# A change to a kernel

A Trainium2 kernel in raw Bass. Each change is traced through the code before it is run; then its result is given, and at the end why.

## The inputs

From the reference program:

~~~python
D_MODEL = 1024
BATCH = 1
SEQ = 1024
DEPTH = 2
GRID_W = 64
CTX_LEN = 256
MLA_HEADS = 8
MLA_NOPE = 64
MLA_ROPE = 32
MLA_V = 64
MLA_QK = MLA_NOPE + MLA_ROPE
MLA_WIDTH = MLA_HEADS * MLA_V
Q_RANK = 256
KV_RANK = 128
SC_WIDTH = 256
SC_K = 3
CF_WIDTH = 256
CF_K = 31
D_MIX = MLA_WIDTH + SC_WIDTH + CF_WIDTH
IN_SPLITS = (Q_RANK, KV_RANK, MLA_ROPE, MLA_WIDTH, SC_WIDTH, SC_WIDTH, SC_WIDTH, SC_WIDTH, 2 * CF_WIDTH, CF_WIDTH)
D_IN = Q_RANK + KV_RANK + MLA_ROPE + MLA_WIDTH + 4 * SC_WIDTH + 3 * CF_WIDTH
ROPE_THETA = 10000.0
Q_BLOCK = 128
EPS = 1e-6
LN_EPS = 1e-5
DEPTH_2 = 1
N_BRANCH = 3
BRANCH_WIDTH = 512
SSM_HEADS = 8
SSM_HEAD_DIM = 64
SSM_INNER = 512
SSM_GROUPS = 2
SSM_STATE = 128
SSM_CONV = 4
SSD_CHUNK = 128
SSM_XBC = SSM_INNER + 2 * SSM_GROUPS * SSM_STATE
SB_HEADS = 4
SB_HEAD_DIM = 128
SB_INNER = 512
SB_BLOCK = 128
GDN_HEADS = 4
GDN_HEAD_DIM = 128
GDN_INNER = 512
GDN_CONV = 4
GDN_CHUNK = 64
MOE_GROUPS = 4
EXPERTS_PER_GROUP = 8
N_EXPERTS = 32
def setup_inputs(seed=0):
    out = dict(first_inputs(seed))
    for name, value in second_inputs(seed + 1).items():
        if name != "x":
            out[name + "_2"] = value
    return out
def setup_inputs(seed=0):
    import zlib
    import numpy as np
    out = dict(_drawn_inputs(seed))
    spreads = {}
    factors = {'ctx': 4.997,
     'q_norm_w': 8.0,
     'kv_norm_w': 8.0,
     'q_head_norm_w': 8.0,
     'k_head_norm_w': 8.0,
     'cf_conv_b': 7.451,
     'cf_ln_w': 8.0,
     'cf_ln_b': 8.0,
     'cf_pw_b': 7.261,
     'b_ada_2': 3.131,
     'norm_mix_2': 8.0,
     'norm_ffn_2': 6.846,
     'ssm_conv_b_2': 33.77,
     'ssm_d_2': 64.0,
     'ssm_norm_2': 8.0,
     'sb_q_norm_2': 8.0,
     'sb_k_norm_2': 8.0,
     'gdn_a_log_2': 2.676,
     'gdn_norm_2': 8.0,
     'b_group_2': 25.211,
     'b_router_2': 8.0}
    for name, (base, spread) in spreads.items():
        noise = np.random.default_rng([zlib.crc32(name.encode()), seed]).standard_normal(out[name].shape)
        drawn = base * np.exp(spread * noise) if base else spread * noise
        out[name] = jnp.asarray(drawn.astype(out[name].dtype))
    for name, factor in factors.items():
        out[name] = (out[name] * factor).astype(out[name].dtype)
    return out
~~~

## The kernel

This version passes the check below. Parts that the changes do not touch are left out, as marked.

~~~python
from contextlib import ExitStack, contextmanager
import numpy as np
import concourse.bass as bass
from concourse import mybir
ALU = mybir.AluOpType
ACT = mybir.ActivationFunctionType
AX = mybir.AxisListType
F32 = mybir.dt.float32
F32R = mybir.dt.float32r
P = 128
D = 1024
DK = D // P
SEQ = 1024
CTX = 256
T1 = CTX + SEQ
# ... lines 16 to 37 left out
def sbuf(nc, name, shape, dtype):
    return nc.sbuf_tensor(f"{name}_{nc.next_id()}", shape, dtype)
@contextmanager
def sbuf_views(nc, name, shape):
    with sbuf(nc, name, shape, F32) as plain:
        size = 4 * int(np.prod(shape[1:]))
        yield plain, nc.alloc_sbuf_tensor_at(f"{name}_r{nc.next_id()}", shape, F32R, offset=nc.sbuf_base - size)
# ... lines 45 to 47 left out
def stage(nc, names):
    with ExitStack() as es:
        sems = {n: es.enter_context(nc.semaphore(n)) for n in names.split()}
# ... lines 51 to 53 left out
        for first in runs:
# ... lines 55 to 57 left out
            nc.sync.sem_clear(range(first, end))
# ... lines 59 to 107 left out
def load_vectors(nc, k, a):
    rows, tiles = vector_rows(a)
    k.at = {name: (tile, row) for name, tile, row, _, _, _, _ in rows}
    with ExitStack() as es, stage(nc, "cleared mats_in rows_in turned copied") as s, nc.Block() as block:
        raw = es.enter_context(sbuf(nc, "vector_rows", [P, 4, P], F32))
        ps = es.enter_context(psum(nc, "vector_turned", [P, 4, P], F32))
# ... lines 114 to 118 left out
        def _(sp):
            sp.dma_start(k.mats[:, :, :], a.mats).then_inc(s.mats_in, 16)
            sp.wait_ge(s.cleared, 2)
            for _, tile, row, n, ap, first, width in rows:
                sp.dma_start(raw[row:row + n, tile, first:first + width], ap).then_inc(s.rows_in, 16)
# ... lines 124 to 150 left out
def split_matmul(nc, out, lhs, rhs, start, stop, **kw):
    nc.tensor.matmul(out, lhs[1], rhs[0], start=start, stop=False, **kw)
    nc.tensor.matmul(out, lhs[0], rhs[1], start=False, stop=False, **kw)
    return nc.tensor.matmul(out, lhs[0], rhs[0], start=False, stop=stop, **kw)
def all_ones(k):
    return k.ones[:, :].unsqueeze(1).broadcast_to([P, DK, P])
def split_h(k, j, t0, w):
    return k.x_r[:, j, t0:t0 + w], k.h_r[:, j, t0:t0 + w]
def split_gemm(nc, k, name, parts, blocks, extra=None, after=None):
    nb = len(blocks)
    per = 2 * nb
    names = "w_in0 w_in1 split products evacuated " + (extra[0] if extra else "")
    with ExitStack() as es, stage(nc, names) as s, nc.Block() as block:
        w, rest = es.enter_context(sbuf_views(nc, f"{name}_w", [P, 2, DK, P]))
        hi = es.enter_context(sbuf(nc, f"{name}_hi", [P, 2, DK, P], F32R))
        ps = [es.enter_context(psum(nc, f"{name}_ps{t}", [P, 512], F32)) for t in range(per)]
        w_in = s.all[0:2]
# ... lines 168 to 170 left out
        def _(sp):
            sp.sem_inc(s.products, 2 * per)
            def load(g, slot, part, p, turn):
                for c in range(2):
                    sp.wait_ge(s.products, g * per + (per + (c + 1) * nb))
                    sp.dma_start(w[:, c, :, :], part[1](p)[:, :, c * P:(c + 1) * P]).then_inc(w_in[c], 16)
# ... lines 177 to 180 left out
        def _(pool):
            def split(g, slot, part, p, turn):
                for c in range(2):
                    pool.wait_ge(w_in[c], g * 16 + 16)
                    nc.gpsimd.tensor_tensor(hi[:, c, :, :], w[:, c, :, :], all_ones(k), ALU.mult).then_inc(s.split, 1)
                    pool.wait_ge(s.split, g * 4 + (2 * c + 1))
                    nc.gpsimd.tensor_tensor(rest[:, c, :, :], w[:, c, :, :], hi[:, c, :, :].bitcast(F32), ALU.subtract)\
                        .then_inc(s.split, 1)
            walk(pool, split)
        @block.tensor
        def _(pe):
            def products(g, slot, part, p, turn):
                for c in range(2):
                    pe.wait_ge(s.split, g * 4 + (2 * c + 2))
                    for b in range(nb):
                        t = c * nb + b
                        t0, width, _ = blocks[b]
                        pe.wait_ge(s.evacuated, g * per + (t + 1))
# ... lines 199 to 201 left out
                        last.then_inc(s.products, 1)
            walk(pe, products)
        @block.scalar
        def _(act):
            act.sem_inc(s.evacuated, per)
            def evacuate(g, slot, part, p, turn):
                if len(part) > 3:
                    part[3](act, s, g)
                for c in range(2):
                    for b in range(nb):
                        t = c * nb + b
                        act.wait_ge(s.products, g * per + (2 * per + t + 1))
# ... lines 214 to 217 left out
def gemm(nc, k, name, parts, rhs, widths, dk=DK, extra=None, slots=2):
    nb = len(widths)
    per = 2 * nb
    names = " ".join(f"w_in{i}" for i in range(slots)) + " products evacuated " + (extra[0] if extra else "")
    with ExitStack() as es, stage(nc, names) as s, nc.Block() as block:
        w = es.enter_context(sbuf(nc, f"{name}_w", [P, slots, dk, 256], F32))
        ps = [es.enter_context(psum(nc, f"{name}_ps{t}", [P, 512], F32)) for t in range(per)]
        w_in = s.all[0:slots]
# ... lines 226 to 228 left out
        def _(sp):
            sp.sem_inc(s.products, slots * per)
            def load(g, slot, part, p, turn):
                sp.wait_ge(s.products, (g + 1) * per)
                sp.dma_start(w[:, slot, :, :], part[1](p)).then_inc(w_in[slot], 16)
            walk(sp, load)
        @block.tensor
        def _(pe):
            def products(g, slot, part, p, turn):
                pe.wait_ge(w_in[slot], turn * 16 + 16)
                for c in range(2):
                    for b in range(nb):
                        t = c * nb + b
                        pe.wait_ge(s.evacuated, g * per + (t + 1))
# ... lines 243 to 245 left out
                        last.then_inc(s.products, 1)
            walk(pe, products)
        @block.scalar
        def _(act):
            act.sem_inc(s.evacuated, per)
            def evacuate(g, slot, part, p, turn):
                if len(part) > 3:
                    part[3](act, s, g)
                for c in range(2):
                    for b in range(nb):
                        t = c * nb + b
                        act.wait_ge(s.products, g * per + (slots * per + t + 1))
# ... lines 258 to 261 left out
def cols_of(w, first, pair):
    return w.rearrange("(k p) n -> p k n", p=P)[:, :, bass.ds(pair * 256 + first, 256)]
# ... lines 264 to 289 left out
def rms_modulate(nc, k, blocks, factor, mod, shift_at, kept=None):
    src, dst = k.x, k.h
    names = "kept0 kept1 kept2 squared summed logged root_ready scaled shifted rounded rest"
    with ExitStack() as es, stage(nc, names) as s, nc.Block() as block:
# ... lines 294 to 296 left out
        ps = [es.enter_context(psum(nc, f"rm_ps{i}", [P, 512], F32)) for i in range(2)]
        if kept is not None:
            @block.sync
            def _(sp):
                for i, (t0, w, _) in enumerate(blocks):
                    sp.dma_start(kept[:, :, t0:t0 + w], src[:, :, t0:t0 + w]).then_inc(s.all[i], 16)
# ... lines 303 to 305 left out
        def _(act):
            nc.scalar.preload_act_table_set(LN_EXP)
            def round_block(act, i):
                t0, w, which = blocks[i]
                act.wait_ge(s.all[i], 16)
                for j in range(DK):
                    act.wait_ge(s.scaled, i * DK + j + 1)
                    nc.scalar.activation(k.x_r[:, j, t0:t0 + w], dst[:, j, t0:t0 + w], ACT.Identity,
                                         bias=mod[:, shift_at + j, which:which + 1]).then_inc(s.rounded, 1)
            for i, (t0, w, _) in enumerate(blocks):
                for j in range(DK):
                    n = i * DK + j
                    if n >= 4:
                        act.wait_ge(s.summed, n - 3)
                    nc.scalar.activation(sq[n % 4][:, 0:w], src[:, j, t0:t0 + w], ACT.Square)\
                        .then_inc(s.squared, 1)
                act.wait_ge(s.summed, (i + 1) * DK)
# ... lines 323 to 334 left out
        def _(pe):
            for i, (t0, w, _) in enumerate(blocks):
                if i >= 2:
                    pe.wait_ge(s.logged, i - 1)
                for j in range(DK):
                    n = i * DK + j
                    pe.wait_ge(s.squared, n + 1)
                    nc.tensor.matmul(ps[i % 2][:, 0:w], k.ones[:, :], sq[n % 4][:, 0:w],
                                     start=j == 0, stop=j == DK - 1).then_inc(s.summed, 1)
        @block.vector
        def _(dve):
            def take_rest(i):
                t0, w, which = blocks[i]
                for j in range(DK):
                    dve.wait_ge(s.rounded, i * DK + j + 1)
                    nc.vector.scalar_tensor_tensor(k.h_r[:, j, t0:t0 + w], dst[:, j, t0:t0 + w],
                                                   mod[:, shift_at + j, which:which + 1],
                                                   k.x_r[:, j, t0:t0 + w].bitcast(F32), ALU.add, ALU.subtract)\
                        .then_inc(s.rest, 1)
# ... lines 354 to 376 left out
        ps = [es.enter_context(psum(nc, f"ti_ps{i}", [P, 4, P], F32)) for i in range(4)]
# ... lines 378 to 408 left out
        ps = [es.enter_context(psum(nc, f"to_ps{i}", [P, 4, P], F32)) for i in range(4)]
# ... lines 410 to 441 left out
def short_branch(nc, k, l, blocks, u, sc):
    def program(block, s, walk, prime):
        @block.vector
        def _(dve):
# ... lines 446 to 452 left out
            for c in range(2):
                for t, q, n in segs:
                    o = sc[:, c, t:t + n]
                    for tap in range(SC_K):
                        i = u[:, c, q + PAD - SC_K // 2 + tap:q + PAD - SC_K // 2 + tap + n]
                        wt = col(k, f"sc_w{l}", 2 * tap + c)
# ... lines 459 to 466 left out
def conv_branches(nc, k, l, w_in, cf_pw, blocks, u, sc):
# ... lines 468 to 472 left out
    def place(t):
        return t if t < CTX else t - CTX + GAP
    with ExitStack() as es:
# ... lines 476 to 489 left out
        def long_conv(block, s, walk, prime):
            @block.vector
            def _(dve):
# ... lines 493 to 497 left out
                for tap in range(CF_K):
                    for c in range(2):
                        o = z[:, c, lo:lo + n_out]
                        i = u[:, c, lo + tap:lo + tap + n_out]
                        wt = col(k, f"cf_w{l}", 2 * tap + c)
                        if tap == 0:
                            step(nc.vector.tensor_scalar(o, i, wt, col(k, f"cf_b{l}", c), ALU.mult, ALU.add))
                        else:
                            step(nc.vector.scalar_tensor_tensor(o, i, wt, o, ALU.mult, ALU.add))
        def to_chunks(buf, first, func):
            def evac(p, c, b, ps, slot):
                t0, w, _ = blocks[b]
                at = 2 * p + (first + c)
# ... lines 511 to 514 left out
        split_gemm(nc, k, "gates", [(3, lambda p: cols_of(w_in, C_SC, p), to_chunks(sc, 0, ACT.Copy)),
                              (2, lambda p: cols_of(w_in, C_GA, p), to_chunks(k.y, 0, ACT.Silu)),
                              (1, lambda p: cols_of(w_in, C_GB, p), to_chunks(k.y, 4, ACT.Silu)),
                              (1, lambda p: cols_of(w_in, C_GC, p), to_chunks(k.y, 6, ACT.Silu))],
             blocks, extra=("conv_step", long_conv))
        names = "summed centred squared spread logged root normed affine_done pw_in pointed biased"
        with ExitStack() as es2, stage(nc, names) as s, nc.Block() as block:
# ... lines 522 to 530 left out
            def zb(c, b):
                t0, w, _ = blocks[b]
                return z[:, c, place(t0):place(t0) + w]
# ... lines 534 to 537 left out
            def _(pe):
                for b in range(nb):
                    for c in range(2):
                        last = nc.tensor.matmul(mean[b][:, 0:w_ids[b]], k.ones[:, :], zb(c, b), start=c == 0, stop=c == 1)
                    last.then_inc(s.summed, 1)
# ... lines 543 to 549 left out
                for b in range(nb):
                    pe.wait_ge(s.affine_done, 2 * (b + 1))
                    for m in range(2):
                        n = 2 * b + m
                        if n >= 2:
                            pe.wait_ge(s.biased, n - 1)
# ... lines 556 to 580 left out
            def _(dve):
                for b in range(nb):
                    dve.wait_ge(s.summed, b + 1)
# ... lines 584 to 591 left out
                for b in range(nb):
                    t0, w, _ = blocks[b]
                    for m in range(2):
                        dve.wait_ge(s.pointed, 2 * b + m + 1)
                        y = k.y[:, 6 + m, t0:t0 + w]
                        nc.vector.scalar_tensor_tensor(y, po[m][:, 0:w], col(k, f"pw_b{l}", m), y,
                                                       ALU.add, ALU.mult).then_inc(s.biased, 1)
def latents(nc, k, w_in, cq, ckv, kr, blocks, l, extra):
# ... lines 600 to 607 left out
    split_gemm(nc, k, "latent", [(1, lambda p: cols_of(w_in, C_CQ, p), evac_q),
                           (1, lambda p: cols_of(w_in, C_CKV, p), evac_kv)], blocks, extra)
# ... lines 610 to 613 left out
def norm_groups(nc, k, items):
# ... lines 615 to 618 left out
    with ExitStack() as es, stage(nc, "squared summed logged rooted normed") as s, nc.Block() as block:
# ... lines 620 to 622 left out
        ps = [es.enter_context(psum(nc, f"ng_ps{i}", [P, 512], F32)) for i in range(2)]
        @block.scalar
        def _(act):
            nc.scalar.preload_act_table_set(LN_EXP)
            def squares(i):
                if i >= 2:
                    act.wait_ge(s.summed, i - 1)
# ... lines 630 to 632 left out
            for i, (chunks, scale) in enumerate(items):
# ... lines 634 to 636 left out
                act.wait_ge(s.summed, i + 1)
# ... lines 638 to 646 left out
        def _(pe):
            for i, (chunks, _) in enumerate(items):
# ... lines 649 to 655 left out
                last.then_inc(s.summed, 1)
# ... lines 657 to 663 left out
def attention(nc, k, a, l, last, cq, ckv, kr, ahead):
    scale = float(QK) ** -0.5
    NT = T1 // P
    half_keys = T1 // 2
# ... lines 668 to 691 left out
    def at_h(name, n, dtype=F32):
        return nc.alloc_sbuf_tensor_at(f"{name}_{nc.next_id()}", [P, T1], dtype, offset=k.h_at + 4 * T1 * n)
# ... lines 694 to 700 left out
    whole, hi, rest = {"q": qt, "k": kt}, {"q": q_hi, "k": k_hi}, {"q": q_rest, "k": k_rest}
    w_head = {x: k.vec[:, k.at[f"{x}_head{l}"][0], k.at[f"{x}_head{l}"][1]:k.at[f"{x}_head{l}"][1] + 1] for x in "qk"}
    names = ("k_in sel_in q_in rope_in set_once ident_made kr_made kr_squared kr_step krope_made "
             "v_made v_kept projected squared summed logged rooted rope_step scaled hi_made rest_made "
             "max_scores maxed combined max_row negated scored exped weighed den_logged inverted divided gated "
             "ahead_in0 ahead_in1 added")
    with ExitStack() as es, stage(nc, names) as s, nc.Block() as block:
# ... lines 708 to 714 left out
        krope = sb("krope", [P, T1])
# ... lines 716 to 730 left out
        def _(sp):
# ... lines 732 to 741 left out
            for n, (c, c0) in enumerate(adds):
                if n >= 2:
                    sp.wait_ge(s.added, conds * (n - 1))
                sp.dma_start(wa[n % 2][:, :], w_next[:, c, c0:c0 + AHEAD]).then_inc(ahead_in[n % 2], 16)
        @block.gpsimd
        def _(pool):
            once = Chain(pool, s.set_once)
            one = k.ones[QK:QK + 1, 0:1].broadcast_to([1, T1])
# ... lines 750 to 757 left out
        def _(pe):
# ... lines 759 to 776 left out
            def sum_squares(g, i):
# ... lines 778 to 781 left out
                nc.tensor.matmul(J[0:QK, 3, 0:w], k.ones[0:QK, 0:QK], squares_of(i), start=True, stop=True)\
                    .then_inc(s.summed, 1)
# ... lines 784 to 828 left out
            def score(g, n):
# ... lines 830 to 839 left out
                split_matmul(nc, S[m % 2][:, 0:w], [x[0:QK + 1, keys] for x in K], [x[0:QK + 1, queries] for x in Q],
# ... lines 841 to 873 left out
        def _(act):
            def square(g, i):
# ... lines 876 to 878 left out
                if g:
                    act.wait_ge(s.summed, g * NB)
                if i > first_k + 2:
                    act.wait_ge(s.summed, upto(g, first_k - 1))
                w = made[i][2]
                nc.scalar.activation(squares_of(i)[0:rows, :], J[0:rows, i % 3, 0:w], ACT.Square).then_inc(s.squared, 1)
            def root(g, i):
                r = rs[i % 2][0:QK, 0:made[i][2]]
                act.wait_ge(s.summed, upto(g, i))
# ... lines 888 to 895 left out
            def round_made(g, i):
                kind, t0, w = made[i]
                act.wait_ge(s.scaled, upto(g, i))
                nc.scalar.activation(hi[kind][g % 2][0:QK, t0:t0 + w], whole[kind][g % 2][0:QK, t0:t0 + w], ACT.Copy)\
                    .then_inc(s.hi_made, 1)
            def negate_max(g):
                first = min(q_tiles) * P
                act.wait_ge(s.max_row, g + 1)
                nc.scalar.activation(q_hi[g % 2][QK:QK + 1, first:T1],
                                     J[0:1, 0:3, :].rearrange("p a b -> p (a b)")[:, first:T1],
# ... lines 906 to 967 left out
        def _(dve):
# ... lines 969 to 995 left out
            def take_rest(g, i):
# ... lines 997 to 999 left out
                nc.vector.tensor_tensor(rest[kind][g % 2][0:QK, t], whole[kind][g % 2][0:QK, t],
                                        hi[kind][g % 2][0:QK, t].bitcast(F32), ALU.subtract).then_inc(s.rest_made, 1)
# ... lines 1002 to 1036 left out
            def add_ahead(x):
                n, i = divmod(x, conds)
                c, c0 = adds[n]
                dve.wait_ge(ahead_in[n % 2], 16 * (n // 2 + 1))
                if x:
                    dve.wait_ge(s.added, x)
                total = acc[:, i * cols_next + c0:i * cols_next + c0 + AHEAD]
                nc.vector.scalar_tensor_tensor(total, wa[n % 2][:, :], k.cond[:, c, i:i + 1], total, ALU.mult, ALU.add)\
                    .then_inc(s.added, 1)
            dve.wait_ge(s.rope_in, 16)
            for b, (t0, w, _) in enumerate(ALL_BLOCKS):
                own, other = krope[NOPE:QK, t0:t0 + w], t2[NOPE:QK, 0:w]
                dve.wait_ge(s.kr_squared, b + 1)
                if t0 < CTX:
                    nc.vector.tensor_scalar(own, J[NOPE:QK, b, 0:w], w_head["k"][NOPE:QK, :], None, ALU.mult)\
                        .then_inc(s.krope_made, 1)
                    continue
                x = slice(t0 - CTX, t0 - CTX + w)
                dve.wait_ge(s.krope_made, b)
                nc.vector.scalar_tensor_tensor(own, J[NOPE:QK, b, 0:w], w_head["k"][NOPE:QK, :], table[NOPE:QK, x],
                                               ALU.mult, ALU.mult)
                nc.vector.scalar_tensor_tensor(other, J[QK:P, b, 0:w], w_head["k"][QK:P, :], table[QK:P, x],
                                               ALU.mult, ALU.mult).then_inc(s.kr_step, 1)
                dve.wait_ge(s.kr_step, b)
                nc.vector.tensor_tensor(own, own, other, ALU.add).then_inc(s.krope_made, 1)
            dve.wait_ge(s.krope_made, 3)
            dve.wait_ge(s.set_once, ONCE)
            for n in range(NI):
                prepare(0, n)
            x = 0
            for g in range(HEADS):
                for n in range(NI):
                    if g + 1 < HEADS:
                        prepare(g + 1, n)
                    if n == 1 and g:
                        divide(g - 1, NQ - 1)
                    if n - 1 in done:
                        divide(g, done.index(n - 1))
                    if n in ahead_slots:
                        add_ahead(x)
                        x += 1
            divide(HEADS - 1, NQ - 1)
    return acc, bias_next, chunks_next, conds, mod_next
def project_residual(nc, k, name, w, src, src_r, blocks, mod, gate_at, kept, sums=None):
    nb = len(blocks)
    per = 2 * nb
# ... lines 1083 to 1118 stand in the diff
            if sums:
                for n in range(conds * n_chunks):
# ... lines 1121 to 1137 stand in the diff
                for t in range(per):
                    if t % nb == 0:
# ... lines 1140 to 1146 stand in the diff
            def round_chunks(chunks):
                for j in chunks:
                    nc.scalar.activation(k.h_r[:, j, 0:total], src[:, j, :], ACT.Copy).then_inc(s.rounded, 1)
            round_chunks(range(early))
            for c in range(2):
                act.wait_ge(w_in[c], 16)
                nc.scalar.activation(hi[:, c, :, :], wt[:, c, :, :], ACT.Copy).then_inc(s.w_rounded, 1)
            round_chunks(range(early, DK))
        @block.vector
        def _(dve):
            def take_rests(chunks):
                for j in chunks:
                    dve.wait_ge(s.rounded, j + 1)
                    nc.vector.tensor_tensor(src_r[:, j, :], src[:, j, :], k.h_r[:, j, 0:total].bitcast(F32),
                                            ALU.subtract).then_inc(s.rest, 1)
            take_rests(range(early))
            for c in range(2):
                dve.wait_ge(s.w_rounded, c + 1)
                nc.vector.tensor_tensor(rest[:, c, :, :], wt[:, c, :, :], hi[:, c, :, :].bitcast(F32), ALU.subtract)\
                    .then_inc(s.w_rest, 1)
            take_rests(range(early, DK))
            if sums:
                dve.wait_ge(s.summed, 1)
                for i in range(2):
                    at = min(i, conds - 1) * n_chunks
# ... lines 1172 to 1178 stand in the diff
                    dve.wait_ge(s.products, g * per + t + 1)
                    n = 2 * g + c
                    x = k.x[:, n, t0:t0 + w_]
                    nc.vector.scalar_tensor_tensor(x, ps[t][:, 0:w_], mod[:, gate_at + n, which:which + 1], x,
                                                   ALU.mult, ALU.add).then_inc(s.added, 1)
def first_block(nc, k, a):
    turn_in(nc, k, k.x, [(a.ctx[0], 0), (a.x[0], CTX)])
    modulation(nc, k, "mod_0", a.w_mod[0], "b_mod0", 3 * DK, k.mods[0], ("c", "c_ctx"))
    with sbuf_views(nc, "branches", [P, DK, T1]) as (k.y, k.y_r):
        for l in range(2):
            first_layer(nc, k, a, l, l == 1)
def first_layer(nc, k, a, l, last):
    mod = k.mods[l]
    if last:
        silu_columns(nc, k, k.cond, ("c_2", "c_2"))
        ahead = (a.w_ada_2[0], "b_ada", 6 * DK, 1, k.mods[2])
    else:
        ahead = (a.w_mod[1], "b_mod1", 3 * DK, 2, k.mods[1])
    with sbuf(nc, f"factor{l}", [P, DK, 2], F32) as factor:
        norm_factors(nc, k, factor, f"norm_w{l}", mod, DK, 2)
        rms_modulate(nc, k, ALL_BLOCKS, factor, mod, 0, k.kept)
    blocks = X_BLOCKS if last else ALL_BLOCKS
    with ExitStack() as es, ExitStack() as conv:
        u = conv.enter_context(nc.sbuf_tensor(f"conv_in{l}", [P, 2, CONV_W + 2 * PAD], F32, side="right"))
        sc = conv.enter_context(nc.sbuf_tensor(f"sc_parts{l}", [P, 6, T1], F32, side="right"))
        conv_branches(nc, k, l, a.w_in[l], a.cf_pw_w[l], blocks, u, sc)
        cq = es.enter_context(sbuf(nc, "cq", [P, 2, T1], F32))
        ckv = es.enter_context(sbuf(nc, "ckv", [P, T1], F32))
        kr = es.enter_context(sbuf(nc, "kr", [ROPE, T1], F32))
        latents(nc, k, a.w_in[l], cq, ckv, kr, ALL_BLOCKS, l, ("sc_step", short_branch(nc, k, l, blocks, u, sc)))
        conv.close()
        sums = attention(nc, k, a, l, last, cq, ckv, kr, ahead)
    project_residual(nc, k, f"out{l}", a.w_out[l], k.y[:, :, blocks[0][0]:T1], k.y_r[:, :, blocks[0][0]:T1],
                     blocks, mod, 2 * DK, k.kept, sums)
I32 = mybir.dt.int32
U32 = mybir.dt.uint32
NT2 = SEQ // P
SSM_HEADS, SSM_HD, SSM_GROUPS = 8, 64, 2
SSM_INNER, SSM_CH = 512, 1024
SB_HEADS, GDN_HEADS = 4, 4
C_Z = 0
C_XBC = C_Z + SSM_INNER
C_DT = C_XBC + SSM_CH
# ... lines 1222 to 1228 left out
SMALL = DECAYS + GDN_HEADS
# ... lines 1230 to 1237 left out
def conv_gemm(nc, k, name, w_in, first, convs, wt, bias, more):
    tile_w, row_w = k.at[wt]
    n_ch = 2 * sum(n for n, _, _ in convs)
    steps = 2 * TAPS
    nb = 2
    per = 2 * nb
    with ExitStack() as es:
# ... lines 1245 to 1250 left out
        for n, buf, chunk0 in convs:
            parts.append((n, lambda p, at=at: cols_of(w_in, first + 256 * at, p), evac, before, (buf, chunk0, at)))
            at += n
        parts += more
        def convolve(block, s, walk, prime):
            @block.vector
            def _(dve):
                prime(dve, s.conv_steps, 2 * steps)
                def pair(g, slot, part, p, turn):
# ... lines 1260 to 1262 left out
                    dve.wait_ge(s.evacuated, (g + 2) * per)
# ... lines 1264 to 1283 left out
                walk(dve, pair)
# ... lines 1285 to 1291 left out
def small_projections(nc, k, a):
    w_in = a.w_in_2[0].rearrange("(k p) n -> p k n", p=P)
    names = "loaded rounded rest wide_made wide_kept products x_step act_step"
    with ExitStack() as es, stage(nc, names) as s, nc.Block() as block:
# ... lines 1296 to 1298 left out
        w_hi, w_rest = (es.enter_context(sbuf(nc, n, [P, DK, SMALL], F32R)) for n in ("small_hi", "small_rest"))
# ... lines 1300 to 1304 left out
        ps = es.enter_context(psum(nc, "small_ps", [P, NT2, SMALL], F32))
        wide_ps = [es.enter_context(psum(nc, f"small_wide{i}", [P, 512], F32)) for i in range(2)]
        @block.sync
        def _(sp):
            loads = [(w[:, :, 0:SSM_HEADS], w_in[:, :, C_DT:C_DT + SSM_HEADS]),
                     (w[:, :, SSM_HEADS:SMALL], w_in[:, :, C_GAB:C_GAB + 2 * GDN_HEADS]),
# ... lines 1311 to 1317 left out
        def _(pe):
            pe.wait_ge(s.rest, 1)
            for b in range(2):
                for j in range(DK):
                    last = split_matmul(nc, wide_ps[b][0:SMALL, :], (w_hi[:, j, :], w_rest[:, j, :]),
# ... lines 1323 to 1327 left out
            last.then_inc(s.products, 1)
        @block.vector
        def _(dve):
            step = Chain(dve, s.x_step)
            dve.wait_ge(s.loaded, 6 * 16)
            dve.wait_ge(s.rounded, 1)
            nc.vector.tensor_tensor(w_rest[:, :, :], w[:, :, :], w_hi[:, :, :].bitcast(F32), ALU.subtract).then_inc(s.rest, 1)
            dve.wait_ge(s.products, 1)
# ... lines 1336 to 1344 left out
        def _(act):
            step = Chain(act, s.act_step)
            act.wait_ge(s.loaded, 6 * 16)
            nc.scalar.activation(w_hi[:, :, :], w[:, :, :], ACT.Copy).then_inc(s.rounded, 1)
# ... lines 1349 to 1357 left out
def delta_prepare(nc, k, v, d):
# ... lines 1359 to 1362 left out
    with ExitStack() as es, stage(nc, names) as s, nc.Block() as block:
# ... lines 1364 to 1455 left out
        def _(dve):
# ... lines 1457 to 1473 left out
            def products(c):
# ... lines 1475 to 1486 left out
                nc.vector.tensor_copy(d.kept[:, 0, c, :], x[:, :, P - 1:P].rearrange("p h o -> p (h o)"))\
                    .then_inc(s.last_kept, 1)
                nc.vector.tensor_copy(d.kept[:, 1, c, :], eg[c % 2][:, :, P - 1:P].rearrange("p h o -> p (h o)"))\
# ... lines 1490 to 1498 left out
            nc.vector.tensor_tensor(d.kept[:, 2, :, :], egc[:, :, :], k.beta[:, :, :], ALU.mult)
            for c in range(NT2):
# ... lines 1501 to 1505 left out
                products(c)
# ... lines 1507 to 1535 left out
def delta_chunks(nc, k, v, d):
    H = GDN_HEADS
    heads = range(H)
    names = ("state_set x_in0 x_in1 ct5_made ct6_made kbg_made kdc_made y_made ys_kept d_made x0_step x1_step w_made wt_kept "
             "v0_made v_made vn_kept s_made state_made sd_made o_made o_kept")
    with ExitStack() as es, stage(nc, names) as s, nc.Block() as block:
# ... lines 1542 to 1544 left out
        ys, wt, vn, kbg, kdc, sd, ct5, ct6 = (per_head(n) for n in ("ys", "wt", "vn", "kbg", "kdc", "sd", "ct5", "ct6"))
# ... lines 1546 to 1548 left out
        x_in = (s.x_in0, s.x_in1)
# ... lines 1550 to 1554 left out
        def _(sp):
            for c in range(NT2):
# ... lines 1557 to 1559 left out
                for image, dst in ((d.image0, x0), (d.image1, x1)):
                    sp.dma_start(dst[c % 2][:, :, :], image[c * H:(c + 1) * H, :].rearrange("h (s t) -> s h t", t=P))\
                        .then_inc(x_in[c % 2], 16)
# ... lines 1563 to 1566 left out
        def _(pe):
            def join32(c):
                pe.wait_ge(x_in[c % 2], 32 * (c // 2 + 1))
# ... lines 1570 to 1605 left out
            def new_values(c):
# ... lines 1607 to 1611 left out
                for h in heads:
                    nc.tensor.matmul(v_ps[c % 2][:, h, :], x1[c % 2][:, h, :], v[:, h, here(c)], start=True, stop=False)
                    m = nc.tensor.matmul(v_ps[c % 2][:, h, :], wt[:, h, :], st[c % 2][:, h, :], start=False, stop=True)
# ... lines 1615 to 1653 left out
        def _(act):
# ... lines 1655 to 1659 left out
            def keep_w(c):
# ... lines 1661 to 1663 left out
                nc.scalar.activation(wt[:, :, :], w_ps[:, :, :], ACT.Copy, scale=-1.0).then_inc(s.wt_kept, 1)
# ... lines 1665 to 1682 left out
        def _(dve):
# ... lines 1684 to 1689 left out
            def keys(c):
# ... lines 1691 to 1693 left out
                nc.vector.tensor_tensor(kbg[:, :, :], k_tok, over_tokens(d.kept[:, 2, c, :], H, P), ALU.mult)\
# ... lines 1695 to 1697 left out
                nc.vector.tensor_tensor(kdc[:, :, :], k_tok, over_tokens(d.kept[:, 0, c, :], H, P), ALU.mult)\
# ... lines 1699 to 1710 left out
            def decay_state(c):
# ... lines 1712 to 1714 left out
                nc.vector.tensor_tensor(sd[:, :, :], st[c % 2][:, :, :], over_tokens(d.kept[:, 1, c, :], H, P), ALU.mult)\
# ... lines 1716 to 1738 left out
def delta_branch(nc, k, a):
    w_in = a.w_in_2[0]
# ... lines 1741 to 1744 left out
    with ExitStack() as es:
# ... lines 1746 to 1748 left out
        conv_gemm(nc, k, "gdn", w_in, C_GQKV, [(4, k.y, 0), (2, v, 0)], "gdn_w", None, [])
# ... lines 1750 to 1752 left out
        with ExitStack() as es2:
            def sb(n, shape):
                return es2.enter_context(sbuf(nc, n, shape, F32))
            d.mt, d.kept = sb("gdn_mt", [P, NT2, H, P]), sb("gdn_kept", [P, 3, NT2, H])
# ... lines 1757 to 1771 left out
def stick_breaking(nc, k, a):
    w_in = a.w_in_2[0].rearrange("(k p) n -> p k n", p=P)
# ... lines 1774 to 1779 left out
    def first(n):
# ... lines 1781 to 1797 left out
    with ExitStack() as es, stage(nc, names) as s, nc.Block() as block:
# ... lines 1799 to 1819 left out
        def w_rest(x):
# ... lines 1821 to 1843 left out
        def _(pool):
            for h in range(H):
                for x in range(2):
                    pool.wait_ge(w_in_sem[x], 16 * (h + 1))
                    nc.gpsimd.tensor_tensor(w_hi(x), w_raw(x), all_ones(k), ALU.mult).then_inc(s.split, 1)
                    pool.wait_ge(s.split, 4 * h + 2 * x + 1)
                    nc.gpsimd.tensor_tensor(w_rest(x), w_raw(x), w_hi(x).bitcast(F32), ALU.subtract).then_inc(s.split, 1)
        @block.tensor
        def _(pe):
# ... lines 1853 to 1861 left out
            def project(p):
                h, i = divmod(p, 4)
                x, b = PIECES[i]
                pe.wait_ge(s.split, 4 * h + 2 * x + 2)
# ... lines 1866 to 1873 left out
            def norm_sum(p):
# ... lines 1875 to 1879 left out
                nc.tensor.matmul(norm_out(p)[:, :], k.ones[:, :], sq[p % 2][:, :], start=True, stop=True).then_inc(s.summed, 1)
            def product(n):
                h, qb, kb = items[n]
                pe.wait_ge(s.normed, 4 * h + (4 if qb or n % per_head == 3 else 3 if n == 2 else 2))
                if n >= 4:
                    pe.wait_ge(s.exped, n - 3)
                c = col0(n)
                nc.tensor.matmul(bank[n % 4][:, c:512], qk[:, h % 2, 1, kb * P:(kb + 1) * P],
                                 qk[:, h % 2, 0, qb * 512 + c:(qb + 1) * 512],
                                 start=True, stop=False, skip_group_check=True).then_inc(s.z_made, 1)
            def sums(n):
                o, c = bank[n % 4], col0(n)
                if diag(n):
                    if n == 0:
                        pe.wait_ge(s.rounded, 2)
# ... lines 1895 to 1938 left out
        def _(act):
# ... lines 1940 to 1943 left out
            nc.scalar.activation(ident_r[:, :], k.ident, ACT.Copy).then_inc(s.rounded, 1)
            act.wait_ge(s.mask_in, 16)
            nc.scalar.activation(mask_r[:, :], mask[:, 1, :], ACT.Copy).then_inc(s.rounded, 1)
# ... lines 1947 to 1949 left out
            def square(p):
                act.wait_ge(s.projected, p + 1)
                if p >= 2:
                    act.wait_ge(s.summed, p - 1)
                nc.scalar.activation(sq[p % 2][:, :], piece_out(p)[:, :], ACT.Square).then_inc(s.squared, 1)
            def root(p):
                act.wait_ge(s.summed, p + 1)
# ... lines 1957 to 2045 left out
def state_inputs(nc, k, a, xbc_rows):
    w_in = a.w_in_2[0]
    n_conv, n_gate = SSM_CH // 256, SSM_INNER // 256
    steps = 2 * TAPS
    per = 4
# ... lines 2051 to 2053 left out
    with ExitStack() as es:
# ... lines 2055 to 2068 left out
        def convolve(block, s, walk, prime):
            @block.vector
            def _(dve):
                for g in range(n_conv):
                    dve.wait_ge(s.evacuated, (g + 2) * per)
# ... lines 2074 to 2096 left out
def scan_and_merge(nc, k, a, xbc_rows, merged_rows):
    H, G, HD = SSM_HEADS, SSM_GROUPS, SSM_HD
    R = H // G
    BK = 4
# ... lines 2101 to 2105 left out
    w_in = a.w_in_2[0].rearrange("(k p) n -> p k n", p=P)
# ... lines 2107 to 2111 left out
    with ExitStack() as es:
# ... lines 2113 to 2116 left out
        with ExitStack() as es2, stage(nc, names) as s, nc.Block() as block:
# ... lines 2118 to 2132 left out
            w, rest = es2.enter_context(sbuf_views(nc, "merge_w", [P, 2, DK + BK, P]))
            hi = sb("merge_hi", [P, 2, DK + BK, P], F32R)
# ... lines 2135 to 2141 left out
            pair = pair_bank[:, G * P:2 * G * P].rearrange("p (g t) -> p g t", g=G)
            norm_ps = row_bank[1][:, 0:G * P].rearrange("p (g t) -> p g t", g=G)
            s_ps = row_bank[0][:, :].rearrange("p (h d) -> p h d", h=H)
            x_in, w_loaded, out_sem, prev_in = (s.x_in0, s.x_in1), (s.w_in0, s.w_in1), (s.out0, s.out1), (s.prev_in0, s.prev_in1)
# ... lines 2146 to 2156 left out
            def _(sp):
                def load_x(c):
# ... lines 2159 to 2162 left out
                    sp.dma_start(xc[c % 2][:, :, :], xbc_rows[:, :, here(c)].rearrange("c p t -> p c t")).then_inc(x_in[c % 2], 16)
# ... lines 2164 to 2179 left out
                for t in range(2, TILES + 2):
# ... lines 2181 to 2183 left out
                    if t - 2 < 2 * PASS:
                        if t - 2 < PASS:
                            sp.wait_ge(s.multiplied, t - 1)
                        else:
                            sp.wait_ge(s.summed, t - 2 - PASS + 1)
                        sp.dma_start(tile_rows(t - 2), sg[q][:, :]).then_inc(out_sem[q], 16)
                    if PASS <= t < TILES:
                        if t >= PASS + 2:
                            sp.wait_ge(s.summed, t - PASS - 1)
# ... lines 2193 to 2199 left out
            def _(pool):
                nc.gpsimd.memset(st[:, :, :], 0.0).then_inc(s.state_set, 1)
                for n in range(NS):
# ... lines 2203 to 2206 left out
                    nc.gpsimd.tensor_tensor(hi[:, u, :, :], w[:, u, :, :], over_heads(k.ones[:, :], DK + BK), ALU.mult)\
                        .then_inc(s.split, 1)
                    pool.wait_ge(s.split, 2 * n + 1)
                    nc.gpsimd.tensor_tensor(rest[:, u, :, :], w[:, u, :, :], hi[:, u, :, :].bitcast(F32), ALU.subtract)\
                        .then_inc(s.split, 1)
            @block.tensor
            def _(pe):
                def state_free(c):
# ... lines 2215 to 2223 left out
                    pe.wait_ge(x_in[c % 2], 16 * (c // 2 + 1))
# ... lines 2225 to 2269 left out
                def tile(t):
# ... lines 2271 to 2273 left out
                    pe.wait_ge(s.split, 2 * n + 2)
# ... lines 2275 to 2301 left out
            def _(act):
# ... lines 2303 to 2324 left out
                def sigmoid(t):
# ... lines 2326 to 2329 left out
                    elif t >= 2:
                        act.wait_ge(s.summed, t - PASS - 1)
# ... lines 2332 to 2363 left out
            def _(dve):
# ... lines 2365 to 2376 left out
                def decay_parts(c):
# ... lines 2378 to 2393 left out
                    dve.wait_ge(x_in[c % 2], 16 * (c // 2 + 1))
# ... lines 2395 to 2436 left out
                def multiply(t):
# ... lines 2438 to 2446 left out
                    V.tensor_tensor(o, sg[q][:, :], pv[q][:, :], ALU.add).then_inc(s.summed, 1)
# ... lines 2448 to 2481 left out
def route(nc, k, a, r):
    T, G, E, NB = NT2, N_GROUPS, PER_GROUP, N_BLOCKS
    names = ("loaded table_zero logits_made dve_step act_step onehot_ready ranks_made slots_ready scattered")
    with ExitStack() as es, stage(nc, names) as s, nc.Block() as block:
# ... lines 2486 to 2496 left out
        m1, m2, first = sb("m1", [P, T]), sb("m2", [P, T]), sb("first", [P, T])
# ... lines 2498 to 2502 left out
        nb, bend = sb("n_blocks", [P, N_EXPERTS]), sb("block_end", [P, N_EXPERTS])
# ... lines 2504 to 2640 left out
def experts(nc, k, a, r):
# ... lines 2642 to 2648 left out
    with ExitStack() as es:
# ... lines 2650 to 2655 left out
        with stage(nc, names) as s, nc.Block() as block:
# ... lines 2657 to 2751 left out
            def _(pe):
# ... lines 2753 to 2761 left out
                def gate_up(b, u):
                    pe.wait_ge(s.x_rest, count(b, 2, 2))
                    for p in range(PIECES):
# ... lines 2765 to 2768 left out
                        pe.wait_ge(s.w_rest, count(b, PIECES, p + 1))
# ... lines 2770 to 2859 left out
            def _(dve):
                def take_rest(b, u, p):
                    dve.wait_ge(s.w_hi, count(b, PIECES, p + 1))
                    nc.vector.tensor_tensor(weights(u, p, True), weights(u, p, False), w_hi[:, p % RING, :, :].bitcast(F32),
                                            ALU.subtract).then_inc(s.w_rest, 1)
# ... lines 2865 to 2906 left out
def combine(nc, k, r, mod, gate_at, out):
    HELD = 4
    names = "spread_ready spread_made spread_kept in0 in1 in2 in3 weighed turned dve_step out_ready out0 out1"
    with ExitStack() as es, stage(nc, names) as s, nc.Block() as block:
# ... lines 2911 to 2939 left out
        def _(act):
# ... lines 2941 to 2943 left out
            for t in range(NT2):
                first = y[t % HELD][:, 0, :]
                act.wait_ge(rows_in[t % HELD], 16 * (t // HELD + 1))
                nc.scalar.activation(first, first, ACT.Copy, scale=r.weight[:, 0, t:t + 1]).then_inc(s.weighed, 1)
# ... lines 2948 to 2973 left out
def second_block(nc, k, a, out):
# ... lines 2975 to 2978 left out
    with ExitStack() as es:
# ... lines 2980 to 2997 left out
        with ExitStack() as es2:
# ... lines 2999 to 3006 left out
            r.slot = es.enter_context(nc.sbuf_tensor("slots", [P, 2, NT2], I32, side="right"))
# ... lines 3008 to 3051 left out
def program(nc, a, out):
    k = named()
    with ExitStack() as es:
# ... lines 3055 to 3067 left out
        k.kept = nc.dram_tensor("x_kept", [P, DK, T1], F32, kind="Internal").ap()
# ... lines 3069 to 3091 left out
~~~

## The check

Each version is built for the chip and then run in the instruction-level simulator with its race detector on. The run must end, and the outputs must be finite and agree with the reference within bounds. A version can fail by a data race, a semaphore race, a deadlock, NaN or inf, wrong values, a read of memory that it has not written, or a refusal by the build. The simulator fills memory that was never written with NaN and refuses most reads of bytes that still belong to an earlier tile.

## Change 1, to the kernel above

~~~diff
--- before.py
+++ after.py
@@ -1083,36 +1083,45 @@
     n_pairs = DK // 2
     first = blocks[0][0]
     total = T1 - first
-    names = "w_in0 w_in1 x_in0 x_in1 rounded rest w_rounded w_rest split products added summed biased"
+    names = "w_in0 w_in1 w_in2 w_in3 x_in0 x_in1 x_in2 x_in3 rounded rest w_rounded w_rest split products added summed biased"
     with ExitStack() as es, stage(nc, names) as s, nc.Block() as block:
-        wt, rest = es.enter_context(sbuf_views(nc, f"{name}_w", [P, 2, DK, P]))
-        hi = es.enter_context(sbuf(nc, f"{name}_hi", [P, 2, DK, P], F32R))
+        wt, rest = es.enter_context(sbuf_views(nc, f"{name}_w", [P, 4, DK, P]))
+        hi = es.enter_context(sbuf(nc, f"{name}_hi", [P, 4, DK, P], F32R))
         ps = [es.enter_context(psum(nc, f"{name}_ps{t}", [P, 512], F32)) for t in range(per)]
         if sums:
             acc, bias, n_chunks, conds, mod_next = sums
             sum_ps = es.enter_context(psum(nc, "ahead_ps", [P, 512], F32))
             tile, row = k.at[bias]
-        w_in, x_in = (s.w_in0, s.w_in1), (s.x_in0, s.x_in1)
+        w_in, x_in = (s.w_in0, s.w_in1, s.w_in2, s.w_in3), (s.x_in0, s.x_in1, s.x_in2, s.x_in3)
         early = DK // 2
+        def place(g, c):
+            return 2 * (g % 2) + c
         @block.sync
         def _(sp):
             for g in range(n_pairs):
                 for c in range(2):
-                    if g:
-                        sp.wait_ge(s.products, (g - 1) * per + (c + 1) * nb)
-                    sp.dma_start(wt[:, c, :, :], cols_of(w, 0, g)[:, :, c * P:(c + 1) * P]).then_inc(w_in[c], 16)
-                if sums and g == 0:
-                    sp.wait_ge(s.summed, 1)
+                    if g >= 2:
+                        sp.wait_ge(s.products, (g - 2) * per + (c + 1) * nb)
+                    sp.dma_start(wt[:, place(g, c), :, :], cols_of(w, 0, g)[:, :, c * P:(c + 1) * P])\
+                        .then_inc(w_in[place(g, c)], 16)
+                if g == 0:
+                    continue
+                if g == 1:
+                    if sums:
+                        sp.wait_ge(s.summed, 1)
+                    sp.dma_start(k.x[:, 0:2, first:T1], kept[:, 0:2, first:T1]).then_inc(x_in[0], 16)
                 pair = slice(2 * g, 2 * g + 2)
-                sp.dma_start(k.x[:, pair, first:T1], kept[:, pair, first:T1]).then_inc(x_in[g % 2], 16)
+                sp.dma_start(k.x[:, pair, first:T1], kept[:, pair, first:T1]).then_inc(x_in[g], 16)
         @block.gpsimd
         def _(pool):
+            pool.wait_ge(s.rest, DK)
             for g in range(1, n_pairs):
                 for c in range(2):
-                    pool.wait_ge(w_in[c], 16 * g + 16)
-                    nc.gpsimd.tensor_tensor(hi[:, c, :, :], wt[:, c, :, :], all_ones(k), ALU.mult).then_inc(s.split, 1)
+                    q = place(g, c)
+                    pool.wait_ge(w_in[q], 16 * (g // 2) + 16)
+                    nc.gpsimd.tensor_tensor(hi[:, q, :, :], wt[:, q, :, :], all_ones(k), ALU.mult).then_inc(s.split, 1)
                     pool.wait_ge(s.split, 4 * (g - 1) + 2 * c + 1)
-                    nc.gpsimd.tensor_tensor(rest[:, c, :, :], wt[:, c, :, :], hi[:, c, :, :].bitcast(F32),
+                    nc.gpsimd.tensor_tensor(rest[:, q, :, :], wt[:, q, :, :], hi[:, q, :, :].bitcast(F32),
                                             ALU.subtract).then_inc(s.split, 1)
         @block.tensor
         def _(pe):
@@ -1121,17 +1130,18 @@
                     last = nc.tensor.matmul(sum_ps[:, n:n + 1], acc[:, n * P:(n + 1) * P], k.ones[:, 0:1],
                                             start=True, stop=True)
                 last.then_inc(s.summed, 1)
-            def product(t, j):
+            def product(g, t, j):
                 c, b = divmod(t, nb)
+                q = place(g, c)
                 t0, w_, _ = blocks[b]
                 here = slice(t0 - first, t0 - first + w_)
-                return split_matmul(nc, ps[t][:, 0:w_], (hi[:, c, j, :], rest[:, c, j, :]),
+                return split_matmul(nc, ps[t][:, 0:w_], (hi[:, q, j, :], rest[:, q, j, :]),
                                     (k.h_r[:, j, here], src_r[:, j, here]), start=j == 0, stop=j == DK - 1)
             pe.wait_ge(s.w_rest, 2)
             for j in range(DK):
                 pe.wait_ge(s.rest, j + 1)
                 for t in range(per):
-                    m = product(t, j)
+                    m = product(0, t, j)
                     if j == DK - 1:
                         m.then_inc(s.products, 1)
             for g in range(1, n_pairs):
@@ -1140,7 +1150,7 @@
                         pe.wait_ge(s.split, 4 * (g - 1) + 2 * (t // nb) + 2)
                     pe.wait_ge(s.added, (g - 1) * per + t + 1)
                     for j in range(DK):
-                        m = product(t, j)
+                        m = product(g, t, j)
                     m.then_inc(s.products, 1)
         @block.scalar
         def _(act):
@@ -1172,7 +1182,7 @@
                     nc.vector.tensor_tensor(mod_next[:, :, i], sum_ps[:, at:at + n_chunks], k.vec[:, tile, row:row + n_chunks],
                                             ALU.add).then_inc(s.biased, 1)
             for g in range(n_pairs):
-                dve.wait_ge(x_in[g % 2], 16 * (g // 2) + 16)
+                dve.wait_ge(x_in[g], 16)
                 for t in range(per):
                     c, b = divmod(t, nb)
                     t0, w_, which = blocks[b]
~~~

### Trace

1. Hunks in order, all in `project_residual`.
 - Names: `w_in0..3` and `x_in0..3` replace two of each, so 13 semaphores become 17.
 - Buffers: `wt`/`rest` (one set of bytes in two views) and `hi` grow from 2 to 4 places.
 - `place(g, c)` is new: 2*(g%2)+c.
 - SP: weight waits lag by two pairs. The `k.x` loads start at g=1, where pairs 0 and 1 are both issued, with one semaphore per pair.
 - Pool: a new wait `s.rest >= DK`, and indices go through q.
 - PE: `product` takes g and reads `hi`/`rest` at q.
 - DVE: waits `x_in[g] >= 16`.

2. Space. Is there room for the growth? One place is DK*P*4 = 4096 B per partition. `wt` is 16384 B and `hi` is 16384 B, so 32768 B against 16384 B before. The `cq`, `ckv`, `kr` and conv stacks are closed before this call. Compare the gates `split_gemm` inside `conv_branches`, which runs with the same `branches` buffer held: its `w` and `hi` take 16384 B, `sc` takes 6*1280*4 = 30720 B, and `u` comes on top. That is above 47104 B over the same base and it fits, so 32768 B fits in the `first_layer` calls. The view `rest` sits at `nc.sbuf_base - size`. `size` is derived from `shape[1:]`, 4*4*8*128 = 16384, so it still lands on `wt`.

3. Weight semaphores. Loads: g=0 goes to places 0,1 (each to 16), g=1 to places 2,3 (each to 16), g=2 to places 0,1 (to 32), g=3 to places 2,3 (to 32). Pool waits `16 * (g // 2) + 16`: g=1 gives 16 on places 2,3; g=2 gives 32 on 0,1; g=3 gives 32 on 2,3. ACT's unchanged `act.wait_ge(w_in[c], 16)` looks at places 0,1, which hold pair 0. The indices agree.

4. Can two DMAs be in flight on one `w_in`, making a partial count pass? The Trainium skill's DMA page warns of exactly that: shared increments from two in-flight DMAs can fill a wait early. For place 0, the g=2 load waits `products >= 0*per + nb`. Those products followed `pe.wait_ge(s.w_rest, 2)`, which followed `w_rounded`, which followed ACT's wait at 16. For place 2, the g=3 load waits `products >= per + nb`; pair 1 products need `split >= 2`, posted after Pool's wait at 16. Each increment is therefore ordered after the previous wait.

5. Reuse of weight bytes. g=2, c=0 overwrites `wt` place 0 (also `rest`). Its last readers are pair 0 matmuls with c=0, that is t=0..nb-1. Their increments come at j=7 in t order, so count nb means t=0..nb-1 are finished, since TensorE matmuls complete in program order. For c=1 the threshold is 2*nb = per, all of pair 0. g=3 waits per+nb and 2*per, the end of pair 1's halves. Pool writes `hi` place 0 for g=2 only after `w_in[0] >= 32`, downstream of the same wait. DVE's write of `rest` place 0 and ACT's read of `wt` precede `w_rest`, hence precede the products. No old reader is left.

6. The g=1 weights load with no wait at all. Who touches places 2,3 before? ACT's `hi[:, c]` and DVE's `rest[:, c]` use c=0,1 only, and PE uses `place(0, c)` = 0,1. The block is inside a new stage. These places are written by DMA, then read by Pool after 16.

7. Split counts. Pool posts 4 per pair; its middle wait is `4 * (g - 1) + 2 * c + 1`: 1, 3 for g=1, then 5, 7, then 9, 11. PE waits `4 * (g - 1) + 2 * (t // nb) + 2`: 2, 4, then 6, 8, then 10, 12. PE then reads q of the same g. For g=2, q = 0,1 holds pair 2's split. Pool cannot overwrite place 2 with pair 3 before pair 1 products finish, by step 4. Pool's read-after-write on `hi` keeps its wait.

8. New `pool.wait_ge(s.rest, DK)`. DVE increments `rest` once for each j in 0..3 and 4..7, a total of 8, with DK = 8. The second group depends on `s.rounded` up to 8 and on `w_rounded`, neither of which needs Pool. It is reachable, and nothing increments `rest` later.

9. `k.x` loads and `acc`. The wait on `s.summed` before the first x load suggests `acc` may lie in bytes that the load overwrites; its allocation is left out. Is any x load now ahead of the sum? At g=0 SP reaches `continue`. At g=1 it waits `summed >= 1`, then issues chunks 0:2, then 2:4. Chunks 4:6 and 6:8 follow on the same sequencer. All four stay behind the wait. The weight DMAs before it touch `wt`. Could a larger `wt` now cover `acc`? The printed lines show no placement of `acc`. The old g=0 weight load was already unguarded while the x load was guarded, which fits `acc` in the x region: 24576 B within 40960 B. That is a residual doubt only.

10. x semaphores and contents. g=1 issues `kept[:, 0:2]` to `x_in[0]` and pair slice(2,4) to `x_in[1]`; g=2 gives 4:6 to `x_in[2]`; g=3 gives 6:8 to `x_in[3]`. Each gets a single 16, and DVE waits `x_in[g] >= 16` before adding to n = 2g+c. All eight chunks are loaded once, and concurrent loads are disjoint from the chunks DVE is updating.

11. Deadlock search. PE sums first, so `summed` rises and the x loads for pairs 0 and 1 are issued without product waits. PE does pair 0, and DVE adds pair 0 with `x_in[0]`. PE pair 1 needs `added` 1.. and `split`; both are available. SP g=2 waits only on pair 0 products, g=3 only on pair 1. DVE pair 2 needs `x_in[2]`, issued after pair 0. For layer 1, nb=2 and per=4; SP's last wait is 8, below the total 16. No cycle closes.

12. Banks and operands. PSUM is unchanged: at nb=3, six banks plus `ahead_ps` make seven. `hi[:, q, :, :]` is [P, DK, P], matching `all_ones(k)`, in SBUF for GpSimd. PE still waits `(g - 1) * per + t + 1` on `added` before reusing a bank.

13. Weighing. No fault is established. The riskiest access is the g=2 weight load onto place 0, closed by `sp.wait_ge(s.products, (g - 2) * per + (c + 1) * nb)`. The x loads over a possible `acc` are closed by `sp.wait_ge(s.summed, 1)`. The unseen placement of `acc` is the remaining risk. The forecast is a pass with the same arithmetic as before.

Verdict before the run: it passes the check (chance of passing: 92 in 100).

### Result

The version passed the check. It also gave the right result on a Trainium2 chip.

## Why change 1 passed

A near version failed with a semaphore race:

~~~text
SemaphoreRace: SP (I-7903) increments semaphore 204:x_in0 from 16 to 32 and is not ordered after DVE (I-8635)'s wait for it >= 16, which can be met by SP (I-7897) (incremented it to 16) and also by this update: on hardware the wait may pass after either.
~~~

From that version to this one:

~~~diff
--- before.py
+++ after.py
@@ -1084,5 +1084,5 @@
     first = blocks[0][0]
     total = T1 - first
-    names = "w_in0 w_in1 w_in2 w_in3 x_in0 x_in1 rounded rest w_rounded w_rest split products added summed biased"
+    names = "w_in0 w_in1 w_in2 w_in3 x_in0 x_in1 x_in2 x_in3 rounded rest w_rounded w_rest split products added summed biased"
     with ExitStack() as es, stage(nc, names) as s, nc.Block() as block:
         wt, rest = es.enter_context(sbuf_views(nc, f"{name}_w", [P, 4, DK, P]))
@@ -1093,5 +1093,5 @@
             sum_ps = es.enter_context(psum(nc, "ahead_ps", [P, 512], F32))
             tile, row = k.at[bias]
-        w_in, x_in = (s.w_in0, s.w_in1, s.w_in2, s.w_in3), (s.x_in0, s.x_in1)
+        w_in, x_in = (s.w_in0, s.w_in1, s.w_in2, s.w_in3), (s.x_in0, s.x_in1, s.x_in2, s.x_in3)
         early = DK // 2
         def place(g, c):
@@ -1112,5 +1112,5 @@
                     sp.dma_start(k.x[:, 0:2, first:T1], kept[:, 0:2, first:T1]).then_inc(x_in[0], 16)
                 pair = slice(2 * g, 2 * g + 2)
-                sp.dma_start(k.x[:, pair, first:T1], kept[:, pair, first:T1]).then_inc(x_in[g % 2], 16)
+                sp.dma_start(k.x[:, pair, first:T1], kept[:, pair, first:T1]).then_inc(x_in[g], 16)
         @block.gpsimd
         def _(pool):
@@ -1183,5 +1183,5 @@
                                             ALU.add).then_inc(s.biased, 1)
             for g in range(n_pairs):
-                dve.wait_ge(x_in[g % 2], 16 * (g // 2) + 16)
+                dve.wait_ge(x_in[g], 16)
                 for t in range(per):
                     c, b = divmod(t, nb)
~~~

The easiest place to break was the completion count of the `k.x` loads. Weight loads now lag by two pairs, so before the x load of g=2 SP's waits on `s.products` reach only `per`, which is pair 0's products. Neither these nor the earlier wait on `s.summed` need anything from DVE's x wait.

In the near version chunks 0:2 and the g=2 load both raised `x_in[0]`. DVE's first wait for 16 could therefore still be open when the second load was issued, and nothing ordered the second load after the completion of the first. The message names this: SP raises `x_in0` from 16 to 32, unordered after DVE's wait for >= 16.

The new names `x_in2 x_in3`, the `.then_inc(x_in[g], 16)` and `dve.wait_ge(x_in[g], 16)` give each pair one semaphore, with one increment and one wait. Nothing later can meet that wait.

The kernel before the change shared two semaphores safely. Its g=2 load came after `s.products` >= 2*`per`, and pair 1's products waited on `s.added` from pair 0, which follows DVE's wait.

The rule comes from the message. The DMA page of the Trainium skill gives the hardware ground: two DMAs in flight on one semaphore can fill a count early. The near version's behaviour on a chip was not run.

The trace in hindsight. The forecast was right. Step 10 decided it: `x_in[0]` to `x_in[3]` each receive a single 16, and DVE waits for `x_in[g]` >= 16. Step 4 applied the same question to the weight semaphores and closed it, since the reload of each place follows products that already needed the earlier wait. The recounts hold: 13 names become 17, places take 32768 B, `per` is 4 for two blocks, and SP's last product wait is 8. Step 9 rested on the unprinted placement of `acc`, and step 2 on a comparison rather than a full sum. The pass settles both for this build and checker, and the chip run gave the right result.

To carry over. When loads are issued earlier by relaxing a wait on a consumer's progress, check for every semaphore they share whether that wait also ordered the next increment after the consumer's previous wait. If it did, and nothing else orders the next increment after that wait or after the increments that it counted, a wait that counts only some of the loads in flight can also be met by another of them; one cure, used here, is to give each load in flight its own semaphore.
